# A change to a kernel

A Trainium2 kernel in raw Bass. Each change is traced through the code before it is run; then its result is given, and at the end why.

## The inputs

From the reference program:

~~~python
D_MODEL = 2048
BATCH = 1
SEQ = 256
DEPTH = 1
HEAD_DIM = 128
MOBA_HEADS = D_MODEL // (2 * HEAD_DIM)
MOBA_BLOCK = 256
MOBA_TOPK = 3
MOBA_Q_CHUNK = 64
DIFF_HEADS = D_MODEL // (4 * HEAD_DIM)
DIFF_V_DIM = 2 * HEAD_DIM
DIFF_Q_BLOCK = 128
ROT_DIM = HEAD_DIM // 4
ROPE_THETA = 500000.0
D_FF = 4 * D_MODEL
PLE_DIM = 256
NORM_EPS = 1e-6
MOBA_WIDTH = MOBA_HEADS * HEAD_DIM
DIFF_QK_WIDTH = DIFF_HEADS * 2 * HEAD_DIM
DIFF_V_WIDTH = DIFF_HEADS * DIFF_V_DIM
IN_WIDTH = 3 * MOBA_WIDTH + 2 * DIFF_QK_WIDTH + DIFF_V_WIDTH + 2 * D_MODEL
F32 = jnp.float32
D_MIX = D_MODEL
MLSTM_HEADS = 4
MLSTM_HEAD_DIM = (D_MIX // 2) // MLSTM_HEADS
MLSTM_WIDTH = MLSTM_HEADS * MLSTM_HEAD_DIM
MLSTM_CHUNK = 64
FOX_HEADS = 8
FOX_HEAD_DIM = (D_MIX - MLSTM_WIDTH) // FOX_HEADS
FOX_WIDTH = FOX_HEADS * FOX_HEAD_DIM
FOX_BLOCK = 128
D_FF_2 = ((8 * D_MODEL // 3 + 255) // 256) * 256
CONV_WIDTH = 3
EPS = 1e-6
IN_TOTAL = sum(IN_SIZES)
_drawn_inputs = setup_inputs
def setup_inputs(seed=0):
    out = dict(first_inputs(seed))
    for name, value in second_inputs(seed + 1).items():
        if name != "x":
            out[name + "_2"] = value
    return out
def setup_inputs(seed=0):
    import zlib
    import numpy as np
    out = dict(_drawn_inputs(seed))
    spreads = {}
    factors = {'diff_subln_g': 3.875,
     'g_mix_post': 4.005,
     'g_mlp_pre': 4.309,
     'g_mlp_post': 5.126,
     'g_ple_pre': 8.0,
     'g_ple_post': 5.414,
     'mix_norm_g_2': 6.448,
     'mlstm_out_g_2': 47.173,
     'fox_q_g_2': 8.0,
     'fox_k_g_2': 8.0,
     'ffn_norm_g_2': 6.694,
     'conv_b_2': 8.0,
     'ple_norm_g_2': 64.0,
     'p_2': 2.802,
     'w_ple_gate_2': 4.215,
     'w_ple_proj_2': 2.804}
    for name, (base, spread) in spreads.items():
        noise = np.random.default_rng([zlib.crc32(name.encode()), seed]).standard_normal(out[name].shape)
        drawn = base * np.exp(spread * noise) if base else spread * noise
        out[name] = __import__('jax').numpy.asarray(drawn.astype(out[name].dtype))
    for name, factor in factors.items():
        out[name] = (out[name] * factor).astype(out[name].dtype)
    return out
~~~

## The kernel

This version passes the check below. Parts that the changes do not touch are left out, as marked.

~~~python
from contextlib import ExitStack
import numpy as np
import concourse.bass as bass
from concourse import mybir
F32 = mybir.dt.float32
F32R = mybir.dt.float32r
ALU = mybir.AluOpType
ACT = mybir.ActivationFunctionType
P = 128
TOK = 256
DM = 2048
KT = DM // P
COL = 256
WIDE = 512
RING = 4
HALF = 4
LEAD = 3
# ... lines 18 to 24 left out
CONST_COLS = {}
def constants():
    parts, at = [], 0
# ... lines 28 to 64 left out
class At:
    def __init__(self, name, i=0, per_g=0, per_u=0, g=0, u=0, outer_turn=0, outer_units=0, outer_cross=0):
        self.g, self.u = G0[name] + g, U0[name] + u
        self.turn = i * (per_g // RING) + outer_turn
        self.units = i * per_u + outer_units
        self.cross = self.u - WIDE0[name]
        self.cross_units = i * per_u + outer_cross
    def halves(self, m):
        return 2 * self.g + m + 2 * RING * self.turn
    def unit(self, u):
        return self.u + u + self.units
    def crossed(self, u):
        return self.cross + u + self.cross_units
class Chain:
    def __init__(self, sem):
        self.sem, self.n, self.dyn = sem, 0, 0
    def step(self, ins):
        ins.then_inc(self.sem, 1)
# ... lines 83 to 109 left out
def two_blocks(nc, a, out):
# ... lines 111 to 113 left out
    def sem(name):
        return ctx.enter_context(nc.semaphore(name))
# ... lines 116 to 118 left out
    X1 = sb("X1", [P, KT, 2, TOK], F32R)
    X2 = sb("X2", [P, KT, 2, TOK], F32R)
    G = sb("G", [P, KT, TOK])
    E = sb("E", [P, KT, TOK])
# ... lines 123 to 129 left out
    gain_rows = sb("gain_rows", [P, 2, WIDE])
# ... lines 131 to 140 left out
    G_tok, E_tok = (b[:, :, :].rearrange("p k t -> p (k t)").rearrange("p (q d) -> p q d", q=2) for b in (G, E))
    t_tok = t[:, :, :, :].rearrange("p a b c -> p (a b c)").rearrange("p (q c) -> p q c", q=2)
# ... lines 143 to 151 left out
    G_MAX, G_FLOOR, G_DECAY = G[:, 0:4, :], G[:, 4:8, :], G[:, 8:16, :]
    def const(name, rows=P):
        lo, hi = CONST_COLS[name]
        return con[0:rows, lo:hi]
    ident, mask, mask_t, tri = (const(n) for n in ("ident", "mask", "mask_t", "tri_ones"))
# ... lines 157 to 160 left out
    pw = ctx.enter_context(nc.psum_tensor("pw", [P, 4, 512], F32))
# ... lines 162 to 168 left out
    def vec(name, k):
        c = col[name]
        return cols[:, bass.ds(c + k, 1)]
    raw_landed = [sem(f"raw_landed{k}") for k in range(RING)]
    const_landed, cols_landed, p_landed = (sem(n) for n in ("const_landed", "cols_landed", "p_landed"))
    first_half_landed, h_landed = [sem(f"first_half_landed{k}") for k in range(2)], sem("h_landed")
    x_landed = [sem(f"x_landed{c}") for c in range(4)]
    squares, x_squared = sem("squares"), sem("x_squared")
    x_sum_ready, col_turned = sem("x_sum_ready"), sem("col_turned")
    gain_row_landed, gain_used = [sem(f"gain_row_landed{k}") for k in range(2)], sem("gain_used")
    diag_ready, row_done, row_ready = sem("diag_ready"), sem("row_done"), sem("row_ready")
    gate_w_landed = sem("gate_w_landed")
    pair_used = sem("pair_used")
    hi_done, lo_done, half_used = sem("hi_done"), sem("lo_done"), sem("half_used")
    cross_done, evac_done = sem("cross_done"), sem("evac_done")
    x_turned, eps_ready, zeros_ready = sem("x_turned"), sem("eps_ready"), sem("zeros_ready")
# ... lines 185 to 192 stand in the diff
    scores_done, logits_done, exp_done, probs_ready = (sem(n) for n in ("scores_done", "logits_done", "exp_done", "probs_ready"))
    probs_turned, pt_ready, pv_done = sem("probs_turned"), sem("pt_ready"), sem("pv_done")
    o_raw, o_squares, o_sums, o_root, o_normed, o_hi, o_ready = (sem(n) for n in ("o_raw", "o_squares", "o_sums", "o_root", "o_normed", "o_hi", "o_ready"))
    sig_done, gated, ple_gated, out_ready = (sem(n) for n in ("sig_done", "gated", "ple_gated", "out_ready"))
    conv_done, hid_done, hid_hi, hid_ready = (sem(n) for n in ("conv_done", "hid_done", "hid_hi", "hid_ready"))
    max_rows_left, floor_rows_left, decay_rows_left = (sem(n) for n in ("max_rows_left", "floor_rows_left", "decay_rows_left"))
    max_rows_landed, floor_rows_landed, decay_rows_landed = (
        sem(n) for n in ("max_rows_landed", "floor_rows_landed", "decay_rows_landed"))
    gates, gate_split_hi, gate_split_lo = sem("gates"), sem("gate_split_hi"), sem("gate_split_lo")
    wt_arg, wt_done, pt_gated, den_done, den_abs = (sem(n) for n in ("wt_arg", "wt_done", "pt_gated", "den_done", "den_abs"))
    qk_squares, qk_root, qk_normed, qk_turned, q_ready, k_ready = (
        sem(n) for n in ("qk_squares", "qk_root", "qk_normed", "qk_turned", "q_ready", "k_ready"))
    out_landed = sem("out_landed")
    ple_left, ple_back = sem("ple_left"), sem("ple_back")
    act_steps, dve_steps, pool_steps = sem("act_steps"), sem("dve_steps"), sem("pool_steps")
    def plan(units):
        rows = []
        for u, (form, op, k0, counts) in enumerate(units):
            for q, n in enumerate(counts):
                rows.append((u, form, op, k0 + sum(counts[:q]), n, q == 0, q == len(counts) - 1))
        return rows
    full1 = ("features", X1, 0, (4, 4, 4, 4))
    tokens1 = ("tokens", X1, 0, (4, 4, 4, 4))
    wide1, wide2 = ("wide", X1, 0, 8 * (2,)), ("wide", X2, 0, 8 * (2,))
# ... lines 217 to 219 left out
    OUT1 = GATE = plan([wide1, wide1])
# ... lines 221 to 232 left out
    def _(sp):
# ... lines 234 to 241 left out
        def wide(at, g, w, col0, row0=0, rows=2048):
            for q in range(rows // 512):
                load(at, g + q, w[bass.ds(row0 + q * 512, 512), bass.ds(col0, WIDE)])
        def unit(at, g, w, col0, row0=0, rows=2048):
            step = rows // 2 if rows >= 1536 else rows
            for q in range(rows // step):
                load(at, g + q, w[bass.ds(row0 + q * step, step), bass.ds(col0, COL)])
# ... lines 249 to 351 left out
    def _(pool):
        steps = Chain(pool_steps)
        def gain_row(j, gain):
            pool.dma_start(gain_rows[:, j % 2, :], a[gain][0][(j % 4) * WIDE:(j % 4) * WIDE + WIDE].partition_broadcast(P)).then_inc(gain_row_landed[j % 2], 16)
# ... lines 356 to 372 left out
        for j in range(6, 12):
            pool.wait_ge(gain_used, j - 5)
# ... lines 375 to 395 left out
    def _(act):
        steps = Chain(act_steps)
        A = nc.scalar.activation
        def hi(at, m):
            k = 2 * at.g + m + LEAD
            if isinstance(at.turn, int) and k + 8 * at.turn in (0, 2):
                act.wait_ge(first_half_landed[k // 2], 16)
            else:
                act.wait_ge(raw_landed[(k // 2) % RING], 16 * (k // 2 // RING + 1) + 16 * at.turn)
            if not (isinstance(at.turn, int) and k + 8 * at.turn < RING):
                act.wait_ge(half_used, k - RING + 1 + 8 * at.turn)
            A(split[:, k % RING, :, 0, :], raw[:, (k // 2) % RING, HALF * (k % 2):HALF * (k % 2) + HALF, :], ACT.Copy).then_inc(hi_done, 1)
        def evac(at, m, u):
# ... lines 409 to 417 stand in the diff
                after(m)
        def gained_hi_tile(c, q):
# ... lines 420 to 427 stand in the diff
        def row(r, bank, dst):
            act.wait_ge(row_done, r)
            A(dst, pw[:, bank, 0:TOK], ACT.Copy).then_inc(row_ready, 1)
        def square(k, c, tokens, tiles=(0, 1)):
            for q in tiles:
                if squared(k) or c or q:
                    act.wait_ge(squares, squared(k) + 2 * c + q)
                A(junk[:, :], tokens(q), ACT.Square, accum_out=norm_sq[:, k, q, c:c + 1]).then_inc(squares, 1)
        def square_h(k, c):
            square(k, c, lambda q: h[:, q, columns(c)])
        def gained_hi(e, c, gain):
            for pair in range(2):
                act.wait_ge(x_turned, turned(e) + 2 * c + pair + 1)
                for k in range(2):
                    kt = 4 * c + 2 * pair + k
                    ins = A(X1[:, kt, 0, :], pw[:, 2 * (c % 2) + pair, k * TOK:k * TOK + TOK], ACT.Copy, scale=vec(gain, kt))
                ins.then_inc(x1_hi, 1)
        act.wait_ge(eps_ready, 1)
        A(small[:, 62:63], eps_col, ACT.Sqrt)
        act.wait_ge(cols_landed, 16)
        for c in range(4):
            act.wait_ge(x_landed[c], 16)
            for kt in range(4 * c, 4 * c + 4):
                ins = A(X1[:, kt, 0, :], G[:, kt, :], ACT.Copy, scale=vec("g_mix_pre", kt))
                if kt % 2:
                    ins.then_inc(x1_hi, 1)
            if c < LEAD:
                hi(At("moba"), c - LEAD)
        def set_up_steps(m):
            if m < 2:
                for c in (2 * m, 2 * m + 1):
                    A(x_squares[c], G[:, 4 * c:4 * c + 4, :], ACT.Square).then_inc(x_squared, 1)
            if m == 5:
                act.wait_ge(sums_done, 1)
                A(rn[:, 0, :], pw[:, 0, 0:TOK], ACT.Sqrt, bias=eps_col, scale=1.0 / DM).then_inc(root_done, 1)
            if m == 9:
                act.wait_ge(lam_summed, 1)
                A(small[:, 22:24], pw[:, 1, 0:2], ACT.Exp).then_inc(lam_exps, 1)
# ... lines 466 to 472 left out
        def copy_pt(k, heads):
            for hh in range(heads):
                act.wait_ge(probs_turned, k + hh + 1)
                A(PT[:, hh, :], pw[:, hh, 0:384], ACT.Copy).then_inc(pt_ready, 1)
        def o_heads(k, tile):
            for hh in range(2):
                act.wait_ge(pv_done, k + hh + 1)
                A(X2[:, bass.ds(tile + hh, 1), 0, :], pw[:, 2 + hh, 0:TOK].unsqueeze(1), ACT.Copy).then_inc(o_hi, 1)
        def o_square(n):
            act.wait_ge(o_raw, n + 1)
            A(MX[:, 2:4, :], MX[:, 0:2, :], ACT.Square).then_inc(o_squares, 1)
        def o_norm(n):
            act.wait_ge(o_sums, n + 1)
            A(rn[:, 0, :], pw[:, 1, 0:TOK], ACT.Sqrt, bias=eps_col, scale=1.0 / 256).then_inc(o_root, 1)
        def o_pair(k, n, tile):
            act.wait_ge(o_normed, n + 1)
            A(X2[:, bass.ds(tile, 2), 0, :], MX[:, 0:2, :], ACT.Copy).then_inc(o_hi, 1)
        def gate_a(at, p):
            act.wait_ge(evac_done, at.unit(3) + 1)
            A(G[:, bass.ds(2 * p, 2), :], t[:, 1], ACT.Sigmoid).then_inc(sig_done, 1)
# ... lines 493 to 525 left out
        def branch(i):
            s = At("branch", i, 8, 6)
            def after(m):
# ... lines 529 to 533 left out
                if m in (3, 11):
                    n = m // 8
                    act.wait_ge(evac_done, s.unit(3 * n) + 1)
                    if not (isinstance(i, int) and i + n == 0):
                        act.wait_ge(gated, 2 * i + n)
                    A(sg[:, :, :], t[:, (s.u + 3 * n) % 2], ACT.Sigmoid).then_inc(sig_done, 1)
            each_half(s, BRANCH, after)
        def mix_hi(c):
            act.wait_ge(gated, 2 * c + 2)
            A(X1[:, 4 * c:4 * c + 4, 0, :], G[:, 4 * c:4 * c + 4, :], ACT.Copy).then_inc(x1_hi, 2)
# ... lines 544 to 547 left out
        def plain(name, rows, g=0, u=0, per=(4, 2), **outer):
# ... lines 549 to 551 left out
        def embed(k, operand):
            act.wait_ge(p_turned, k + 1)
            A(operand[:, :, 0, :], pw[:, 2, :].rearrange("p (a t) -> p a t", a=2), ACT.Copy).then_inc(p_hi, 1)
# ... lines 555 to 567 left out
        def proj_unit(at, u, g0):
# ... lines 569 to 572 left out
            act.wait_ge(evac_done, at.unit(u))
            s = (at.u + u) % 2
            A(E_tok[:, :, columns(u)], ps[:, 2 * s:2 * s + 2, :], ACT.Copy).then_inc(evac_done, 1)
# ... lines 576 to 587 left out
        def ffn1(b):
            first = isinstance(b, int) and b == 0
            outer = dict(outer_turn=b * 8, outer_units=b * 12, outer_cross=b * 8)
            def up(i):
                s = At("ffn1", i, 4, 2, **outer)
                def after(m):
# ... lines 594 to 606 left out
                    if m in ((5, 7) if first and isinstance(i, int) else (3, 7)):
# ... lines 608 to 610 left out
                        A(X2[:, bass.ds(4 * i + 2 * u, 2), 0, :], t[:, (s.u + u) % 2], ACT.Copy).then_inc(hid_hi, 1)
                each_half(s, TWO, after)
            def last_down(i):
                s = At("ffn1", i, 8, 2, g=16, u=8, **outer)
                def after(m):
                    if m % 8 == 7:
                        n = 2 * i + m // 8
                        act.wait_ge(evac_done, s.unit(m // 8) + 1)
                        square(3, n, lambda q: G_tok[:, q, columns(n)])
                each_half(s, DOWN, after)
            def end_by_tiles(s):
                last = lambda q: G_tok[:, q, columns(3)]
                for m in range(13):
                    hi(s, m)
                    if m == 7:
                        act.wait_ge(evac_done, s.unit(0) + 1)
                        square(3, 2, lambda q: G_tok[:, q, columns(2)])
                act.wait_ge(tile_summed, 1)
                square(3, 3, last, (0,))
                act.wait_ge(tile_sums, 1)
                A(norm_root[:, 3, 0:1], norm_ms[:, 3, 0:1], ACT.Sqrt, bias=eps_col, scale=1.0 / DM).then_inc(tile_root, 1)
                hi(s, 13)
# ... lines 633 to 641 stand in the diff
                up(0)
            loop(act, steps, 4, 0, up, start=int(first))
            if isinstance(b, int) and b == 3:
                last_down(0)
                end_by_tiles(At("ffn1", 1, 8, 2, g=16, u=8, **outer))
            else:
                loop(act, steps, 2, 0, plain("ffn1", DOWN, 16, 8, (8, 2), **outer))
        ffn1(0)
        act.wait_ge(gate_w_landed, 96)
        A(gate_split[:, :, 0, :], gate_w[:, :, :], ACT.Copy).then_inc(gate_split_hi, 1)
        loop(act, steps, 3, 0, ffn1, start=1)
        ffn1(3)
        def gate_unit(at, m, u, n, free, tokens_used):
            act.wait_ge(half_used, at.halves(m) + 1)
            act.wait_ge(evac_done, at.unit(u))
# ... lines 657 to 660 left out
            for q in range(2):
                ins = A(t_tok[:, q, :], ps[:, 2 * s + q, :], ACT.Sigmoid, scale=norm_col[:, k, q:q + 1])
# ... lines 663 to 665 left out
        def gate1(i):
            s = At("gate1", i, 8, 2)
            def after(m):
                if i == 0 and m == 0:
                    gained_hi_tile(0, 1)
                    gained_hi_tile(1, 1)
                if i == 0 and m == 1:
                    gained_hi(3, 2, "g_ple_pre")
# ... lines 674 to 676 left out
                if i == 0 and m == 3:
                    gained_hi(3, 3, "g_ple_pre")
# ... lines 679 to 683 left out
                if m % 8 == 7:
                    n = 2 * i + m // 8
                    if n == 0:
                        act.wait_ge(norm_done, 5)
                    gate_unit(s, m, m // 8, n, ple_gated, n).then_inc(evac_done, 1)
                    if n == 3:
                        hi(At("proj2"), 0)
                    act.wait_ge(ple_gated, n + 1)
# ... lines 692 to 698 stand in the diff
        s = At("proj2")
        proj_unit(s, 0, 2)
        proj_unit(s, 1, 2)
        hi(s, 1)
        gained_hi(4, 0, "mix_norm_g_2")
        proj_unit(s, 2, 2)
        hi(s, 2)
        proj_unit(s, 3, 2)
        gained_hi(4, 1, "mix_norm_g_2")
        hi(s, 3)
        gained_hi(4, 2, "mix_norm_g_2")
        def gate_step(k, out_, in_, func, **more):
            act.wait_ge(gates, k - 1)
            A(out_, in_, func, **more).then_inc(gates, 1)
        def gate_steps(m):
# ... lines 714 to 725 left out
            if m == 5:
                act.wait_ge(ple_left, 16 * 4)
                gate_step(2, GR[0:16, 0], pw[0:16, 0, TOK:512], ACT.Copy)
                gate_step(5, GR[0:16, 2], GR[0:16, 1], ACT.Abs)
                gate_step(6, GR[0:16, 2], GR[0:16, 2], ACT.Exp, scale=-1.0)
                gate_step(7, GR[0:16, 2], GR[0:16, 2], ACT.Ln, bias=1.0)
            if m == 6:
                gate_step(10, small[:, 0:32], pw[:, 1, 0:32], ACT.Copy)
            if m == 7:
                gate_step(12, GR[0:16, 4], pw[0:16, 2, 0:TOK], ACT.Copy)
# ... lines 736 to 738 left out
        def mlstm(i):
            s = At("mlstm", i, 8, 4)
            first = isinstance(i, int)
            def after(m):
# ... lines 743 to 746 left out
                if m == (12 if first else 5):
# ... lines 748 to 751 left out
                    A(PR[:, 0, TOK:384], PR[:, 0, TOK:384], ACT.Exp, bias=small[:, bass.ds(52 + i, 1)]).then_inc(wt_done, 1)
                if m == (14 if first else 13):
                    act.wait_ge(den_done, i + 1)
                    A(rn[:, 0, :], pw[:, 1, 0:TOK], ACT.Abs).then_inc(den_abs, 1)
                    o_square(i + 4)
                if m == 15:
                    act.wait_ge(evac_done, s.unit(3) + 1)
                    A(sg[:, :, :], t[:, (s.u + 3) % 2], ACT.Sigmoid).then_inc(sig_done, 1)
# ... lines 760 to 765 left out
        def fox(i):
            s = At("fox", i, 12, 6)
            def square_heads(r, b):
                act.wait_ge(evac_done, s.unit(3 * r + b) + 1)
# ... lines 770 to 776 left out
            def root_qk(q):
                act.wait_ge(qk_squares, 2 * q + 2)
                A(qk_norms, qk_sums, ACT.Sqrt, bias=eps_col, scale=1.0 / P).then_inc(qk_root, 1)
            def q_back(q):
                act.wait_ge(qk_turned, 2 * q + 1)
                A(QK[:, 0:2, :], pw[:, 0, :].rearrange("p (h t) -> p h t", h=2), ACT.Copy, scale=gq_scaled).then_inc(q_ready, 1)
# ... lines 783 to 825 left out
        def ffn2(name, b, pairs, k0):
            turn, units, cross_units = (b * 12, b * 20, b * 16) if name == "ffn2" else (0, 0, 0)
            def up(i):
                s = At(name, i, 4, 2, outer_turn=turn, outer_units=units, outer_cross=cross_units)
                def after(m):
# ... lines 831 to 842 left out
                    if m == 7:
                        act.wait_ge(hid_done, 32 + k0 + i + 1)
                        A(X2[:, bass.ds(2 * i, 2), 0, :], t[:, (s.u + 1) % 2], ACT.Copy).then_inc(hid_hi, 1)
# ... lines 846 to 883 left out
    def _(dve):
        steps = Chain(dve_steps)
        TT, STT = nc.vector.tensor_tensor, nc.vector.scalar_tensor_tensor
        def settled():
            dve.wait_ge(dve_steps, steps.done())
        def lo(at, m):
            k = 2 * at.g + m + LEAD
            dve.wait_ge(hi_done, k + 1 + 8 * at.turn)
            TT(split[:, k % RING, :, 1, :], raw[:, (k // 2) % RING, HALF * (k % 2):HALF * (k % 2) + HALF, :],
               split[:, k % RING, :, 0, :], ALU.subtract).then_inc(lo_done, 1)
# ... lines 894 to 897 left out
        def evac_normed(at, u, dst, norm=rn[:, 1, :]):
# ... lines 899 to 910 left out
        def evac_values(at, u, k):
            evac_tokens(at, u, k, V)
        def gained_lo(e, c, gain):
            for pair in range(2):
                dve.wait_ge(x1_hi, 8 * e + 2 * c + pair + 1)
                for k in range(2):
                    kt = 4 * c + 2 * pair + k
# ... lines 918 to 938 stand in the diff
            dve.wait_ge(squares, squared(k) + 8)
            nc.vector.tensor_reduce(norm_ms[:, k, :], norm_sq[:, k, :, :], mybir.AxisListType.X, ALU.add).then_inc(sums_done, 1)
        def norm_inverse(k):
            dve.wait_ge(root_done, k + 1)
            nc.vector.reciprocal(norm_col[:, k, :], norm_root[:, k, :]).then_inc(norm_done, 1)
            dve.wait_ge(norm_done, k + 1)
        def norm_diagonal(k):
            for q in range(2):
                ins = nc.vector.tensor_scalar(diag[:, q, :], ident, norm_col[:, k, q:q + 1], None, ALU.mult)
            ins.then_inc(diag_ready, 1)
        def add_normed(k, c, src):
            for q in range(2):
                ins = STT(h[:, q, columns(c)], src(q), norm_col[:, k, q:q + 1], h[:, q, columns(c)], ALU.mult, ALU.add)
            ins.then_inc(h_ready, 1)
        def add_normed_tile(c, q, done):
            STT(h[:, q, columns(c)], G_tok[:, q, columns(c)], norm_col[:, 3, q:q + 1], h[:, q, columns(c)], ALU.mult, ALU.add).then_inc(done, 1)
        def of_G(c):
            return lambda q: G_tok[:, q, columns(c)]
        def of_t(q):
            return t_tok[:, q, :]
        def gain_row(j):
            dve.wait_ge(gain_row_landed[j % 2], 16 * (j // 2 + 1))
            return over(gain_rows[:, j % 2, :], 2)
        def apply_gain(k, n, dst):
            row = gain_row(2 * k - 2 + n)
            dve.wait_ge(squares, squared(k) + 2 * n + 2)
            TT(dst, G_tok[:, :, columns(n)], row, ALU.mult).then_inc(gain_used, 1)
# ... lines 966 to 968 left out
        for c in range(4):
            for kt in range(4 * c, 4 * c + 4):
                if kt % 2 == 0:
                    dve.wait_ge(x1_hi, kt // 2 + 1)
                ins = STT(X1[:, kt, 1, :], G[:, kt, :], vec("g_mix_pre", kt), X1[:, kt, 0, :], ALU.mult, ALU.subtract)
                if kt % 2:
                    ins.then_inc(x1_ready, 1)
# ... lines 976 to 1034 left out
        def o_lo_heads(k, tile):
            for hh in range(2):
                dve.wait_ge(o_hi, k + hh + 1)
                TT(X2[:, bass.ds(tile + hh, 1), 1, :], pw[:, 2 + hh, 0:TOK].unsqueeze(1), X2[:, bass.ds(tile + hh, 1), 0, :], ALU.subtract).then_inc(o_ready, 1)
# ... lines 1039 to 1042 left out
        def o_lo_pair(k, tile):
            dve.wait_ge(o_hi, k + 1)
            TT(X2[:, bass.ds(tile, 2), 1, :], MX[:, 0:2, :], X2[:, bass.ds(tile, 2), 0, :], ALU.subtract).then_inc(o_ready, 1)
# ... lines 1046 to 1080 left out
        def diff(i):
            s = At("diff", i, 8, 4)
            def combine():
# ... lines 1084 to 1091 left out
                STT(PR[:, 0, P:384], PR[:, 1, P:384], small[:, 13:14], PR[:, 0, P:384], ALU.mult, ALU.add).then_inc(probs_ready, 1)
# ... lines 1093 to 1147 left out
        def mix_lo(c):
            dve.wait_ge(x1_hi, 8 + 2 * c + 2)
            TT(X1[:, 4 * c:4 * c + 4, 1, :], G[:, 4 * c:4 * c + 4, :], X1[:, 4 * c:4 * c + 4, 0, :], ALU.subtract).then_inc(x1_ready, 2)
# ... lines 1151 to 1154 left out
        def embed(k, operand):
            dve.wait_ge(p_hi, k + 1)
            TT(operand[:, :, 1, :], pw[:, 2, :].rearrange("p (a t) -> p a t", a=2), operand[:, :, 0, :], ALU.subtract).then_inc(p_ready, 1)
        def out1(i):
            s = At("out1", i, 8, 2)
            def after(m):
                if i == 0 and m == 2:
                    embed(0, X2[:, 12:14])
                if m % 8 == 7:
# ... lines 1164 to 1169 left out
                    TT(G_tok[:, :, columns(n)], wide_sums(s, m, m // 8), row, ALU.mult).then_inc(evac_done, 1)
# ... lines 1171 to 1188 left out
        def ffn1(b):
# ... lines 1190 to 1192 left out
            def up(i):
                s = At("ffn1", i, 4, 2, **outer)
                def after(m):
# ... lines 1196 to 1204 left out
                    if m in ((5, 7) if first and isinstance(i, int) else (3, 7)):
# ... lines 1206 to 1210 left out
                        STT(tile, tile, 0.0, tile, ALU.max, ALU.mult).then_inc(hid_done, 1)
                        dve.wait_ge(hid_hi, k + 1)
                        TT(X2[:, bass.ds(4 * i + 2 * u, 2), 1, :], tile, X2[:, bass.ds(4 * i + 2 * u, 2), 0, :], ALU.subtract).then_inc(hid_ready, 1)
                each_half(s, TWO, after)
            def down(i):
                s = At("ffn1", i, 8, 2, g=16, u=8, **outer)
                def after(m):
# ... lines 1218 to 1220 left out
                    if m % 8 == 7:
                        u = m // 8
                        dst = G_tok[:, :, columns(2 * i + u)]
                        if first:
                            nc.vector.tensor_copy(dst, wide_sums(s, m, u)).then_inc(evac_done, 1)
                        else:
                            dve.wait_ge(evac_done, s.unit(u))
                            TT(dst, dst, wide_sums(s, m, u), ALU.add).then_inc(evac_done, 1)
                each_half(s, DOWN, after)
            def end_by_tiles(s):
                bank = 2 * ((s.u + 1) % 2)
                cs = columns(3)
                for m in range(13):
                    lo(s, m)
                    if m in (1, 9):
                        n = 1 + m // 8
                        apply_gain(3, n, G_tok[:, :, columns(n)])
                    if m == 7:
                        dve.wait_ge(evac_done, s.unit(0))
                        TT(G_tok[:, :, columns(2)], G_tok[:, :, columns(2)], wide_sums(s, m, 0), ALU.add).then_inc(evac_done, 1)
                dve.wait_ge(evac_done, s.unit(1))
                dve.wait_ge(tile_made, 1)
                TT(G_tok[:, 0, cs], G_tok[:, 0, cs], ps[:, bank, :], ALU.add).then_inc(tile_summed, 1)
                dve.wait_ge(gain_row_landed[1], 16 * 4)
                dve.wait_ge(tile_summed, 1)
                steps.step(TT(t_tok[:, 0, :], G_tok[:, 0, cs], gain_rows[:, 1, :], ALU.mult))
                dve.wait_ge(squares, squared(3) + 7)
                nc.vector.tensor_reduce(norm_ms[:, 3, 0:1], norm_sq[:, 3, 0:1, :], mybir.AxisListType.X, ALU.add).then_inc(tile_sums, 1)
                dve.wait_ge(tile_root, 1)
                nc.vector.reciprocal(norm_col[:, 3, 0:1], norm_root[:, 3, 0:1]).then_inc(tile_norm, 1)
                dve.wait_ge(tile_norm, 1)
                add_normed_tile(0, 0, tile_h)
                lo(s, 13)
                add_normed_tile(1, 0, tile_h)
                gained_lo_tile(0, 0)
                dve.wait_ge(half_used, s.halves(15) + 1)
                TT(G_tok[:, 1, cs], G_tok[:, 1, cs], ps[:, bank + 1, :], ALU.add).then_inc(evac_done, 1)
                lo(s, 14)
                lo(s, 15)
# ... lines 1260 to 1272 stand in the diff
            if last:
                down(0)
                end_by_tiles(At("ffn1", 1, 8, 2, g=16, u=8, **outer))
            else:
                loop(dve, steps, 2, 0, down)
        ffn1(0)
        dve.wait_ge(gate_split_hi, 1)
        TT(gate_split[:, :, 1, :], gate_w[:, :, :], gate_split[:, :, 0, :], ALU.subtract).then_inc(gate_split_lo, 1)
        loop(dve, steps, 3, 8, ffn1, start=1)
        ffn1(3)
        def gate1(i):
            s = At("gate1", i, 8, 2)
            def after(m):
# ... lines 1286 to 1289 left out
                if i == 0 and m == 1:
                    gained_lo(3, 2, "g_ple_pre")
                    dve.wait_ge(gain_used, 4)
                    add_normed(3, 3, of_t)
                if i == 0 and m == 3:
                    gained_lo(3, 3, "g_ple_pre")
# ... lines 1296 to 1298 left out
                    norm_inverse(4)
                if i == 1 and m == 2:
                    embed(1, X2[:, 12:14])
                if m % 8 == 1 and (i or m > 7):
                    n = 2 * i + m // 8 - 1
                    apply_gain(5, n, G_tok[:, :, columns(n)])
                if m % 8 == 7:
# ... lines 1306 to 1312 stand in the diff
        norm_sum(5)
        dve.wait_ge(ple_gated, 4)
        apply_gain(5, 3, t_tok)
        norm_inverse(5)
        dve.wait_ge(gain_used, 8)
        s = At("proj2")
        add_normed(5, 0, of_G(0))
        add_normed(5, 1, of_G(1))
        gained_lo(4, 0, "mix_norm_g_2")
        lo(s, 1)
        add_normed(5, 2, of_G(2))
        gained_lo(4, 1, "mix_norm_g_2")
        lo(s, 2)
        add_normed(5, 3, of_t)
        gained_lo(4, 2, "mix_norm_g_2")
        lo(s, 3)
        def gate_steps(m):
# ... lines 1330 to 1335 left out
            if m == 5:
# ... lines 1337 to 1343 left out
                STT(GR[0:16, 3], GR[0:16, 1], 0.0, GR[0:16, 2], ALU.min, ALU.subtract).then_inc(gates, 1)
                for pad in pads:
                    steps.step(nc.vector.memset(pad[:, 0:P], 0.0))
            if m == 7:
                dve.wait_ge(gates, 12)
                TT(GR[0:4, 0], pw[0:4, 3, 0:TOK], GR[0:4, 4], ALU.subtract).then_inc(gates, 1)
# ... lines 1350 to 1357 left out
        def weights_argument(i):
# ... lines 1359 to 1363 left out
            TT(PR[:, 0, TOK:384], mask_t[:, TOK:384], row1, ALU.subtract).then_inc(wt_arg, 1)
        def mlstm(i):
            s = At("mlstm", i, 8, 4)
            first = isinstance(i, int)
            def after(m):
# ... lines 1369 to 1383 left out
                if m == (13 if first else 9):
                    dve.wait_ge(wt_done, i + 1)
                    dve.wait_ge(scores_done, 17 + i)
                    STT(PT[:, 0, :], pw[:, 2, 0:384], MLSTM_SCALE, PR[:, 0, :], ALU.mult, ALU.mult).then_inc(pt_gated, 1)
# ... lines 1388 to 1412 left out
        def fox(i):
            s = At("fox", i, 12, 6)
            def norm_qk(q):
# ... lines 1416 to 1418 left out
                for tile in range(4):
                    for hh in range(2):
                        n = 2 * tile + hh
                        cs = slice(hh * P, hh * P + P)
                        ins = nc.vector.tensor_scalar(MX[:, tile, cs], MX[:, tile, cs], qk_norms[:, n:n + 1], None, ALU.mult)
                ins.then_inc(qk_normed, 1)
            def k_back(q):
                dve.wait_ge(qk_turned, 2 * q + 2)
                nc.vector.tensor_scalar(QK[:, 2:4, :], pw[:, 1, :].rearrange("p (h t) -> p h t", h=2), vec("fox_k_g_2", 0), None, ALU.mult).then_inc(k_ready, 1)
            def decay(q):
                for hh in range(2):
                    rows = G_DECAY[:, 2 * q + hh, :]
# ... lines 1431 to 1468 left out
        def add_h(at, m, u, n):
            cs = columns(n)
            dve.wait_ge(evac_done, at.unit(u))
            TT(h[:, :, cs], h[:, :, cs], wide_sums(at, m, u), ALU.add).then_inc(evac_done, 1)
# ... lines 1473 to 1485 left out
        def ffn2(name, b, pairs, k0):
            turn, units, cross_units = (b * 12, b * 20, b * 16) if name == "ffn2" else (0, 0, 0)
            tile0 = b * 16 if name == "ffn2" else 32
            def up(i):
# ... lines 1490 to 1492 left out
                def after(m):
# ... lines 1494 to 1515 left out
                    if m == 7:
# ... lines 1517 to 1522 left out
                        TT(X2[:, bass.ds(2 * i, 2), 1, :], tile, X2[:, bass.ds(2 * i, 2), 0, :], ALU.subtract).then_inc(hid_ready, 1)
# ... lines 1524 to 1545 left out
        def gate2(i):
            s = At("gate2", i, 8, 2)
            def after(m):
# ... lines 1549 to 1556 left out
                if m % 8 == 7:
                    n = 2 * i + m // 8
                    for q in range(2):
# ... lines 1560 to 1565 left out
                        TT(h[:, q, columns(n)], h[:, q, columns(n)], t_tok[:, q, :], ALU.add).then_inc(out_ready, 1)
# ... lines 1567 to 1570 left out
    def _(pe):
        MM, T = nc.tensor.matmul, nc.tensor.transpose
# ... lines 1573 to 1576 left out
        def blocks(at, m, u, form, op, b0, tiles, first, last, tokens=(0, 1)):
# ... lines 1578 to 1599 left out
        def each_half(at, rows, ready=None, before=None, start=0):
            for m, (u, form, op, k0, per, first, last) in list(enumerate(rows))[start:]:
                if before:
                    before(m)
                if first:
                    unit_start(at, u)
                if ready:
                    ready(m, u, k0 + per)
                pe.wait_ge(lo_done, at.halves(m) + 1)
                blocks(at, m, u, form, op, 0, range(k0, k0 + per), first, last).then_inc(half_used, 1)
        def by_tiles(at, rows, m0, before):
            for q in range(2):
                for m in range(m0, m0 + 4):
                    u, form, op, k0, per, first, last = rows[m]
# ... lines 1614 to 1616 left out
                    if q == 0:
                        pe.wait_ge(lo_done, at.halves(m) + 1)
                    ins = blocks(at, m, u, form, op, 0, range(k0, k0 + per), first, last, (q,))
                    if q == 1:
                        ins.then_inc(half_used, 1)
                    elif m0 and m == m0 + 3:
                        ins.then_inc(tile_made, 1)
# ... lines 1624 to 1630 stand in the diff
                if u == 0:
                    pe.wait_ge(x1_ready, 8 * e + upto // 2)
            return ready
        def turn(e, c):
            if c >= 2:
                pe.wait_ge(x1_ready, 8 * e + 2 * c - 2)
            for pair in range(2):
                for k in range(2):
                    kt = 4 * c + 2 * pair + k
                    for q in range(2):
                        ins = T(pw[:, 2 * (c % 2) + pair, k * TOK + q * P:k * TOK + q * P + P], h[:, q, kt * P:kt * P + P], ident)
# ... lines 1642 to 1651 left out
        def set_up_steps(m):
# ... lines 1653 to 1657 left out
            if m == 8:
                pe.wait_ge(row_ready, 1)
                for q in range(2):
                    ins = T(pw[:, 0, q * P:q * P + P], mix_rn[:, q * P:q * P + P], ident)
# ... lines 1662 to 1679 left out
        def weigh_heads(at, u, k):
            pe.wait_ge(evac_done, at.unit(u) + 1)
# ... lines 1682 to 1709 left out
        def diff(i):
            s = At("diff", i, 8, 4)
            def before(m):
# ... lines 1713 to 1718 left out
                if m == 15:
                    pe.wait_ge(evac_done, s.unit(2) + 1)
# ... lines 1721 to 1788 left out
                loop(pe, Chain(None), 2, 0, lambda i: each_half(At("ffn1", i, 8, 2, g=16, u=8, **outer), DOWN, hidden))
        def first_turn(m, q):
            if (m, q) == (3, 1):
                pe.wait_ge(tile_h, 1)
                turn_tile(0, 0)
        ffn1(0)
        loop(pe, Chain(None), 3, 0, ffn1, start=1)
        ffn1(3)
# ... lines 1797 to 1809 stand in the diff
        def last_turn(m):
            if m == 4:
                turn_normed(3, 1, 3)
        at = At("gate1")
        by_tiles(at, GATE, 0, gate1_turns)
        each_half(at, GATE, x1_is(3), last_turn, start=4)
        each_half(At("gate1", 1, 8, 2), GATE, x1_is(3), lambda m: embed(1) if m == 2 else None)
# ... lines 1817 to 1824 left out
        def gate_steps(m):
            if m in (1, 2):
                turn_normed(4, 2, m + 1)
            if m == 5:
                norm_row(2, 3)
                pe.wait_ge(gate_split_lo, 1)
                for kt in range(KT):
                    MM(pw[0:16, 0, :], gate_split[:, kt, 0, :], X1[:, kt], start=kt == 0, stop=False, skip_group_check=True)
                    ins = MM(pw[0:16, 0, 0:TOK], gate_split[:, kt, 1, :], X1[:, kt, 0, :], start=False, stop=kt == KT - 1, skip_group_check=True)
                ins.then_inc(gates, 1)
            if m == 7:
                pe.wait_ge(row_ready, 3)
                pe.wait_ge(gates, 8)
                for q in range(2):
                    ins = T(pw[:, 1, 16 * q:16 * q + 16], GR[0:16, 3, q * P:q * P + P], ident[0:16, 0:16])
                ins.then_inc(gates, 1)
            if m == 8:
# ... lines 1842 to 1844 left out
                MM(pw[0:4, 3, 0:TOK], ident[0:16, 12:16], GR[0:16, 1], start=True, stop=True).then_inc(gates, 1)
# ... lines 1846 to 1852 left out
        def mlstm(i):
            s = At("mlstm", i, 8, 4)
            first = isinstance(i, int)
            def before(m):
# ... lines 1857 to 1860 left out
                if m == (13 if first else 9):
                    pe.wait_ge(evac_done, s.unit(1) + 1)
# ... lines 1863 to 1867 left out
                if m == (15 if first else 13):
                    pe.wait_ge(pt_gated, i + 1)
                    pe.wait_ge(evac_done, s.unit(2) + 1)
# ... lines 1871 to 1975 left out
~~~

## The check

Each version is built for the chip and then run in the instruction-level simulator with its race detector on. The run must end, and the outputs must be finite and agree with the reference within bounds. A version can fail by a data race, a semaphore race, a deadlock, NaN or inf, wrong values, a read of memory that it has not written, or a refusal by the build. The simulator fills memory that was never written with NaN and refuses most reads of bytes that still belong to an earlier tile. The race detector takes semaphore waits and drains, with what follows from them, as order. Queue order serves between TensorE's matmuls and transposes, except in the row-tile case below; on another engine it does not order a compute instruction's write after an earlier compute instruction's read, whatever the distance. It also counts as data races, when nothing orders them, two engines on one PSUM bank and 32-partition quadrant, reads included; two matmuls from different row tiles of one tiling mode into one bank and quadrant; and two Pool instructions in which different Q7 cores both read or both write the same 16 partitions, the cores being counted from each operand's start partition. A wait on an engine's compute instruction covers its earlier compute instructions. Most reads of SBUF or PSUM bytes last written under another tensor's name are refused, padding included.

## Change 1, to the kernel above

~~~diff
--- before.py
+++ after.py
@@ -185,8 +185,8 @@
     p_turned, p_hi, p_ready = sem("p_turned"), sem("p_hi"), sem("p_ready")
     lam_parts, lam_summed, lam_exps = (sem(n) for n in ("lam_parts", "lam_summed", "lam_exps"))
     sums_done, root_done, norm_done = sem("sums_done"), sem("root_done"), sem("norm_done")
-    tile_made, tile_summed, tile_sums, tile_root, tile_norm, tile_h = (
-        sem(n) for n in ("tile_made", "tile_summed", "tile_sums", "tile_root", "tile_norm", "tile_h"))
+    tile_made, tile_summed, tile_sums, tile_root, tile_norm, tile_h, tile_hi, tile_lo = (
+        sem(n) for n in ("tile_made", "tile_summed", "tile_sums", "tile_root", "tile_norm", "tile_h", "tile_hi", "tile_lo"))
     h_ready = sem("h_ready")
     x1_hi, x1_ready = sem("x1_hi"), sem("x1_ready")
     rope_done = sem("rope_done")
@@ -409,9 +409,9 @@
             s = (at.u + u) % 2
             act.wait_ge(half_used, at.halves(m) + 1)
             A(cross[:, s], ps[:, 2 * s:2 * s + 2, TOK:512], ACT.Copy).then_inc(cross_done, 1)
-        def each_half(at, rows, after, final=False):
+        def each_half(at, rows, after, final=False, begun=0):
             for m, (u, form, _, _, _, _, last) in enumerate(rows):
-                if not (final and m + LEAD >= len(rows)):
+                if m >= begun and not (final and m + LEAD >= len(rows)):
                     hi(at, m)
                 if last and form != "wide":
                     evac(at, m, u)
@@ -420,8 +420,9 @@
             act.wait_ge(x_turned, TURNED3 + 2 * q + c + 1)
             for k in range(4):
                 kt = 4 * c + k
-                ins = A(X1[:, kt, 0, q * P:q * P + P], pw[:, 2 * c + q, k * P:k * P + P], ACT.Copy, scale=vec("g_ple_pre", kt))
-            ins.then_inc(x1_hi, 1)
+                ins = A(X1[:, kt, 0, q * P:q * P + P], pw[:, 2 * c + k // 2, (k % 2) * P:(k % 2) * P + P], ACT.Copy, scale=vec("g_ple_pre", kt))
+                if k % 2:
+                    ins.then_inc(x1_hi if k == 3 else tile_hi, 1)
         def root(k):
             act.wait_ge(sums_done, k + 1)
             A(norm_root[:, k, :], norm_ms[:, k, :], ACT.Sqrt, bias=eps_col, scale=1.0 / DM).then_inc(root_done, 1)
@@ -633,9 +634,10 @@
                 hi(s, 14)
                 gained_hi_tile(0, 0)
                 hi(s, 15)
+                gained_hi_tile(1, 0)
                 act.wait_ge(evac_done, s.unit(1) + 1)
                 square(3, 3, last, (1,))
-                gained_hi_tile(1, 0)
+                hi(At("gate1"), 0)
                 act.wait_ge(sums_done, 4)
                 A(norm_root[:, 3, 1:2], norm_ms[:, 3, 1:2], ACT.Sqrt, bias=eps_col, scale=1.0 / DM).then_inc(root_done, 1)
             if first:
@@ -692,7 +694,7 @@
                     square(5, n, lambda q: G_tok[:, q, columns(n)])
                 if i == 1 and m == 2:
                     embed(1, X2[:, 12:14])
-            each_half(s, GATE, after)
+            each_half(s, GATE, after, begun=1 - i)
         gate1(0)
         gate1(1)
         root(5)
@@ -918,21 +920,24 @@
                     ins = STT(X1[:, kt, 1, :], pw[:, 2 * (c % 2) + pair, k * TOK:k * TOK + TOK], vec(gain, kt), X1[:, kt, 0, :], ALU.mult, ALU.subtract)
                 ins.then_inc(x1_ready, 1)
         def gained_lo_tile(c, q):
-            dve.wait_ge(x1_hi, 8 * 3 + 2 * q + c + 1)
+            dve.wait_ge(tile_hi, 2 * q + c + 1)
             for k in range(4):
+                if k == 2:
+                    dve.wait_ge(x1_hi, 8 * 3 + 2 * q + c + 1)
                 kt = 4 * c + k
                 ts = slice(q * P, q * P + P)
-                ins = STT(X1[:, kt, 1, ts], pw[:, 2 * c + q, k * P:k * P + P], vec("g_ple_pre", kt), X1[:, kt, 0, ts], ALU.mult, ALU.subtract)
-            ins.then_inc(x1_ready, 1)
+                ins = STT(X1[:, kt, 1, ts], pw[:, 2 * c + k // 2, (k % 2) * P:(k % 2) * P + P], vec("g_ple_pre", kt), X1[:, kt, 0, ts], ALU.mult, ALU.subtract)
+                if k % 2:
+                    ins.then_inc(x1_ready if k == 3 else tile_lo, 1)
         def wide_sums(at, m, u):
             dve.wait_ge(half_used, at.halves(m) + 1)
             s = (at.u + u) % 2
             return ps[:, 2 * s:2 * s + 2, :]
         def evaced(at, u):
             dve.wait_ge(evac_done, at.unit(u) + 1)
-        def each_half(at, rows, after, final=False):
+        def each_half(at, rows, after, final=False, begun=0):
             for m in range(len(rows)):
-                if not (final and m + LEAD >= len(rows)):
+                if m >= begun and not (final and m + LEAD >= len(rows)):
                     lo(at, m)
                 after(m)
         def norm_sum(k):
@@ -1260,13 +1265,14 @@
                 gained_lo_tile(1, 0)
                 dve.wait_ge(squares, squared(3) + 8)
                 nc.vector.tensor_reduce(norm_ms[:, 3, 1:2], norm_sq[:, 3, 1:2, :], mybir.AxisListType.X, ALU.add).then_inc(sums_done, 1)
-                dve.wait_ge(evac_done, s.unit(1) + 1)
-                TT(t_tok[:, 1, :], G_tok[:, 1, cs], gain_rows[:, 1, :], ALU.mult).then_inc(gain_used, 1)
+                lo(At("gate1"), 0)
                 dve.wait_ge(root_done, 4)
                 nc.vector.reciprocal(norm_col[:, 3, 1:2], norm_root[:, 3, 1:2]).then_inc(norm_done, 1)
                 dve.wait_ge(norm_done, 4)
                 add_normed_tile(0, 1, h_ready)
                 add_normed_tile(1, 1, h_ready)
+                dve.wait_ge(evac_done, s.unit(1) + 1)
+                TT(t_tok[:, 1, :], G_tok[:, 1, cs], gain_rows[:, 1, :], ALU.mult).then_inc(gain_used, 1)
             if first:
                 up(0)
             loop(dve, steps, 4, 2, up, start=int(first))
@@ -1306,7 +1312,7 @@
                     n = 2 * i + m // 8
                     dve.wait_ge(evac_done, s.unit(m // 8) + 1)
                     TT(G_tok[:, :, columns(n)], E_tok[:, :, columns(n)], t_tok, ALU.mult).then_inc(ple_gated, 1)
-            each_half(s, GATE, after)
+            each_half(s, GATE, after, begun=1 - i)
         gate1(0)
         gate1(1)
         lo(At("proj2"), 0)
@@ -1624,7 +1630,7 @@
         def turn_tile(c, q):
             for k in range(4):
                 kt = 4 * c + k
-                ins = T(pw[:, 2 * c + q, k * P:k * P + P], h[:, q, kt * P:kt * P + P], ident)
+                ins = T(pw[:, 2 * c + k // 2, (k % 2) * P:(k % 2) * P + P], h[:, q, kt * P:kt * P + P], ident)
             ins.then_inc(x_turned, 1)
         def x1_is(e):
             def ready(m, u, upto):
@@ -1797,13 +1803,14 @@
         pe.wait_ge(tile_h, 2)
         turn_tile(1, 0)
         def gate1_turns(m, q):
-            if (m, q) == (3, 0):
+            if (m, q) == (0, 1):
                 pe.wait_ge(h_ready, 5)
                 turn_tile(0, 1)
-            if (m, q) == (0, 1):
                 pe.wait_ge(h_ready, 6)
                 turn_tile(1, 1)
             if m % 2 == 0:
+                pe.wait_ge(tile_lo, 2 * q + m // 2 + 1)
+            else:
                 pe.wait_ge(x1_ready, 8 * 3 + 2 * q + m // 2 + 1)
             if (m, q) == (2, 1):
                 turn_normed(3, 1, 2)
~~~

### Trace

1. The diff, hunk by hunk.
- Semaphores `tile_hi` and `tile_lo` are added.
- ACT `each_half` gains `begun`, which skips `hi` for m below it.
- `gained_hi_tile` reads bank `2c + k//2`, columns `(k%2)*P`. It increments `tile_hi` after k=1 and `x1_hi` after k=3.
- ACT `end_by_tiles` does `gained_hi_tile(1, 0)` before the `evac_done` wait, and `hi(At("gate1"), 0)` after the last square.
- ACT gate1 passes `begun=1 - i`.
- `gained_lo_tile` mirrors the bank layout and adds `tile_lo`. DVE `each_half` gains `begun`.
- DVE `end_by_tiles` puts `lo(At("gate1"), 0)` after the reduce and moves the `t_tok[:, 1]` multiply to the end.
- DVE gate1 passes `begun=1 - i`.
- PE `turn_tile` writes the new banks.
- `gate1_turns` moves `turn_tile(0, 1)` to (0,1) and splits the X1 wait by parity of m.

2. Do writer and readers agree on addresses? `turn_tile(c,q)` puts k=0,1 in bank 2c at columns 0 and 128, and k=2,3 in bank 2c+1. For c=1, k=3 that is `pw[:, 3, 128:256]`. Both readers use the same expression, so the values agree. Each x1 slice `q*P:q*P+P` is unchanged.

3. The layout no longer depends on q, so `turn_tile(0,1)` overwrites the bytes of `turn_tile(0,0)`. Is that write ordered after the reads? PE does `pe.wait_ge(h_ready, 5)` first. On DVE that increment is `add_normed_tile(0, 1, h_ready)`, issued after `gained_lo_tile(0, 0)` and `gained_lo_tile(1, 0)`; a wait on an engine's compute instruction covers its earlier compute instructions. ACT's reads are covered as well, since DVE waited for `x1_hi` 25 and 26. The same holds for `turn_tile(1,1)` at `h_ready` 6.

4. Do two engines meet on one bank? The Trainium skill's PSUM page counts even two reads on one bank and quadrant as a collision. With c=0, q=0, ACT reads bank 0 twice and raises `tile_hi` to 1. DVE then reads bank 0 while ACT reads bank 1. DVE reaches bank 1 only after `if k == 2: dve.wait_ge(x1_hi, 25)`. ACT's next tile uses banks 2 and 3. `turn_tile(1,0)` writes banks 2 and 3 while DVE or ACT is on 0 and 1. In the q=1 round, PE writes 2 and 3 while ACT reads 0 and 1. ACT's (1,1) read starts at `x_turned` TURNED3+4, after that write. No pair shares a bank.

5. Did banks 1 and 3, now written earlier, have old readers? `turn_tile(0,0)` waits for `tile_h` 1. That follows all earlier DVE work and, through `tile_root`, ACT work up to the first tile's root. After that point ACT issues only `hi` before its first `pw` read. Older readers are therefore ordered.

6. Counts. ACT runs tiles (0,0), (1,0), (0,1), (1,1), so `tile_hi` goes 1, 2, 3, 4, equal to `2q+c+1`. `x1_hi` goes 25 to 28 as before. The DVE order of the q=1 tiles lies in left-out lines 1286 to 1289, which the diff leaves alone. The waits themselves expect (0,1) then (1,1), giving `tile_lo` 3, 4 and `x1_ready` 27, 28. Each tile still adds one to `x1_ready`, so `gained_lo(3, 2)` and `x1_is(3)` (29 at m=4) keep their meaning.

7. Does PE wait for the right X1 tiles? GATE is wide, two tiles per half.
- m=0 reads kt 0,1: `tile_lo` 2q+1.
- m=1 reads kt 2,3: `x1_ready` 24+2q+1.
- m=2 reads kt 4,5: `tile_lo` 2q+2.
- m=3 reads kt 6,7: `x1_ready` 24+2q+2.
Each increment follows the second tile of its pair. The wait covers both hi and lo, as DVE waited for ACT's hi.

8. At (2,1) PE now holds only `tile_lo` 4, where it held `x1_ready` 28, and then `turn_normed(3, 1, 2)` overwrites banks 0 and 1. Could DVE still be reading them? `tile_lo` 4 comes from the middle of `gained_lo_tile(1,1)`, after all of `gained_lo_tile(0,1)`. The rest of (1,1) reads bank 3. The turn for c=3 fills banks 2 and 3, and it waits for `8*3 + 2*3 - 2` = 28, which is the end of (1,1). Both are closed.

9. Deadlock in the tail of ffn1. ACT: `hi(14)`, tile (0,0), `hi(15)`, tile (1,0), then `evac_done`. Tile (1,0) needs PE's `turn_tile(1,0)`, which needs `tile_h` 2. DVE gives that straight after `lo(s, 13)`, before any wait on tile (0,0). PE's last half needs lo halves only up to `lo(s, 12)`. DVE's `evac_done` needs `half_used` for half 15, which follows `turn_tile(0,0)` only. There is no cycle.

10. The early gate1 half. `hi(At("gate1"), 0)` has k = 2g+3 and waits for `half_used` at 2g, that is, ffn1's last half consumed. DVE's evacuation already waited for it. DVE order: reduce (`sums_done` 4), `lo(gate1,0)`, `root_done` 4. ACT order: square, `hi`, `sums_done` 4, Sqrt. `lo` needs only that `hi`, so nothing waits backward. `begun` is 1 for gate1(0) and 0 for gate1(1), so half 3 is split once and half 11 is not lost. Its split slot was released by the same `half_used` wait.

11. Deadlock in gate1. With q=0, PE needs lo halves 0 to 3, all now made in ffn1's tail, and X1 counts up to 26, made before the second norm. At (0,1) it waits for `h_ready` 5 and 6, made without any PE progress. It turns both tiles before waiting for `tile_lo` 3. ACT at m=0 needs only `x_turned`. ACT's `hi` at m=1 needs half 0 used, which comes after that in PE's order and is not needed by the tiles. The chain runs forward.

12. The moved multiply. `TT(t_tok[:, 1, :], G_tok[:, 1, cs], ...)` keeps its `evac_done` wait directly in front. Did anything between rely on that wait? The reduce reads squares, `lo` reads `raw`, and the two tile adds read G_tok columns 0 and 1, gained before `tile_norm`. None reads `cs`. The reader `add_normed(3, 3, of_t)` waits for `gain_used` 4, which is this increment. Pool's refill of `gain_rows` slot 1 for j=9 waits for `gain_used` 4 too, so the row lives long enough.

13. X1 writes by the earlier `gained_hi_tile(1, 0)`: the down phase reads X2, and up's X1 matmuls precede the PE turn that ACT awaits. While PE reads token columns 0:128, the q=1 tiles write 128:256. No overlap.

14. Operand rules: each STT has one PSUM tensor and one SBUF tensor, column slices, all from partition 0. Transposes stay inside one bank. All new semaphores are incremented by one engine each. These are legal.

15. Weighing: no fault was found. The riskiest new access is the q=1 transpose over q=0's bytes in `pw`, closed by `pe.wait_ge(h_ready, 5)`. Next comes the weakened wait at (2,1), closed by DVE order behind `tile_lo` 4. What remains open is only the left-out lines around gate1's first DVE steps. The forecast is a pass.

Verdict before the run: it passes the check (chance of passing: 88 in 100).

### Result

The version passed the check. It also gave the right result on a Trainium2 chip.

## Why change 1 passed

A near version failed with a data race:

~~~text
PsumBankConflict: PSUM bank conflict (core 0): DVE READ(pw) and the earlier Activation READ(pw) both use PSUM bank 4, partitions 0-31, and nothing orders them: the earlier instruction is Activation instruction #766 and engine DVE is only synchronized with Activation instructions through #764.
Prior Instruction I-2817 : ACT Activation out=[dt.float32r@X1_set+1536:[[8192, 128], [1, 128]]] in=[dt.float32@pw_set+384:[[2048, 128], [1, 128]], 0, dt.float32@cols_set+35:[[288, 128], [1, 1]], 0] func=ActivationFunctionType.Copy  update:S[x1_hi]++1
[cut]
~~~

From that version to this one:

~~~diff
--- before.py
+++ after.py
@@ -421,5 +421,5 @@
             for k in range(4):
                 kt = 4 * c + k
-                ins = A(X1[:, kt, 0, q * P:q * P + P], pw[:, 2 * c + q, k * P:k * P + P], ACT.Copy, scale=vec("g_ple_pre", kt))
+                ins = A(X1[:, kt, 0, q * P:q * P + P], pw[:, 2 * c + k // 2, (k % 2) * P:(k % 2) * P + P], ACT.Copy, scale=vec("g_ple_pre", kt))
                 if k % 2:
                     ins.then_inc(x1_hi if k == 3 else tile_hi, 1)
@@ -927,5 +927,5 @@
                 kt = 4 * c + k
                 ts = slice(q * P, q * P + P)
-                ins = STT(X1[:, kt, 1, ts], pw[:, 2 * c + q, k * P:k * P + P], vec("g_ple_pre", kt), X1[:, kt, 0, ts], ALU.mult, ALU.subtract)
+                ins = STT(X1[:, kt, 1, ts], pw[:, 2 * c + k // 2, (k % 2) * P:(k % 2) * P + P], vec("g_ple_pre", kt), X1[:, kt, 0, ts], ALU.mult, ALU.subtract)
                 if k % 2:
                     ins.then_inc(x1_ready if k == 3 else tile_lo, 1)
@@ -1631,5 +1631,5 @@
             for k in range(4):
                 kt = 4 * c + k
-                ins = T(pw[:, 2 * c + q, k * P:k * P + P], h[:, q, kt * P:kt * P + P], ident)
+                ins = T(pw[:, 2 * c + k // 2, (k % 2) * P:(k % 2) * P + P], h[:, q, kt * P:kt * P + P], ident)
             ins.then_inc(x_turned, 1)
         def x1_is(e):
~~~

The easiest break is a bank shared by ACT and DVE once DVE's first half of a tile starts on `tile_hi`, before ACT has finished that tile. In the near version both engines read `pw[:, 2 * c + q, k * P:k * P + P]`, one bank for all four k. After `tile_hi`, DVE reads k=0 while ACT still reads k=2 and k=3 of the same bank. The message shows this: the Activation is a read at `pw_set+384` (k=3, c=0, q=0) that updates `x1_hi`, and DVE is synchronized only through #764, two instructions earlier. The four copies of a tile are issued back to back, so #764 is the k=1 copy with `tile_hi`.

Here `pw[:, 2 * c + k // 2, (k % 2) * P:(k % 2) * P + P]` puts k=0,1 in one bank and k=2,3 in the next. DVE enters the second only after `if k == 2: dve.wait_ge(x1_hi, 8 * 3 + 2 * q + c + 1)`. The rule is in the check's text and the PSUM page: two engines on one bank and quadrant collide, reads included. Because q no longer picks the bank, `turn_tile(0, 1)` reuses bytes of `turn_tile(0, 0)`; `pe.wait_ge(h_ready, 5)` orders that.

The trace in hindsight. The forecast was right. Step 4 decided it, with step 3 for the reused bytes. Step 9's "PE's last half needs lo halves only up to `lo(s, 12)`" is right: with `LEAD = 3`, `lo(at, m)` makes half `2 * at.g + m + LEAD`, so `lo(s, 12)` makes half 15. Step 10 has a wrong number in "half 11 is not lost": `GATE` has 16 halves and `At("gate1", 1, 8, 2)` has turn 2, so m=0 of gate1(1) splits gate1's half 16 + 3 = 19. Its conclusion stands, since `begun` is 0 there and that half is still split. Steps 5 and 6 lean on left-out lines: step 5 on older `pw` readers, and step 6 on the DVE order of the q=1 tiles, which it says is left out. The pass settles both for the simulator.

To carry over. When a consumer on another engine is released part way through a PSUM tile, check that the part still being read or written by the first engine lies in another bank or quadrant, and that any bytes reused by the new layout are ordered by a wait.
